# A change to a kernel

A Trainium2 kernel in raw Bass. Each change is traced through the code before it is run; then its result is given, and at the end why.

## The inputs

From the reference program:

~~~python
D_MODEL = 1024
BATCH = 1
SEQ = 256
DEPTH = 1
CHUNK = 64
N_META = 16
BLOCK = math.gcd(N_META, CHUNK)
N_MIXERS = 2
N_LAYERS_A = (DEPTH + N_MIXERS - 1) // N_MIXERS
N_LAYERS_B = DEPTH // N_MIXERS
EPS = 1e-6
D_FF = 2816
A_HEADS = 8
A_DK = D_MODEL // 2 // A_HEADS
A_DV = D_MODEL // A_HEADS
A_CONV = 4
A_QK = A_HEADS * A_DK
A_V = A_HEADS * A_DV
A_COLS = 2 * A_QK + 2 * A_V + 2 * A_HEADS
B_HEADS = 8
B_DK = 128
B_DV = D_MODEL // B_HEADS
B_F = B_HEADS * B_DK
B_I = B_HEADS * B_DV
B_COLS = 2 * B_F + 2 * B_I
DEPTH_2 = 2
HEAD_DIM = 64
N_ATT_HEADS = 8
ATT_WIDTH = N_ATT_HEADS * HEAD_DIM
N_CONV_GROUPS = 8
CONV_WIDTH = 512
MIX_WIDTH = ATT_WIDTH + CONV_WIDTH
IN_COLS = 4 * ATT_WIDTH + 4 * CONV_WIDTH
CONV_K = 3
DILATED_CONFIGS = ((128, 1), (512, 4), (2048, 16))
NUM_BUCKETS = 32
MAX_DISTANCE = 1024
Q_BLOCK = 128
_drawn_inputs = setup_inputs
def setup_inputs(seed=0):
    out = dict(first_inputs(seed))
    for name, value in second_inputs(seed + 1).items():
        if name != "x":
            out[name + "_2"] = value
    return out
def setup_inputs(seed=0):
    import zlib
    import numpy as np
    out = dict(_drawn_inputs(seed))
    spreads = {}
    factors = {'a_conv_b': 3.932, 'rel_bias_2': 3.425, 'post_norm_g_2': 4.11}
    for name, (base, spread) in spreads.items():
        noise = np.random.default_rng([zlib.crc32(name.encode()), seed]).standard_normal(out[name].shape)
        drawn = base * np.exp(spread * noise) if base else spread * noise
        out[name] = __import__('jax').numpy.asarray(drawn.astype(out[name].dtype))
    for name, factor in factors.items():
        out[name] = (out[name] * factor).astype(out[name].dtype)
    return out
~~~

## The kernel

This version passes the check below. Parts that the changes do not touch are left out, as marked.

~~~python
from contextlib import ExitStack
from functools import partial
import numpy as np
import concourse.bass as bass
from concourse import mybir
F32 = mybir.dt.float32
F32R = mybir.dt.float32r
ALU = mybir.AluOpType
ACT = mybir.ActivationFunctionType
AX_X = mybir.AxisListType.X
P = 128
D = 1024
KT = D // P
S = 256
NMETA = 16
T = S + NMETA
DFF = 2816
NF = DFF // P
NH = 8
EPS = 1e-6
NEG = -1.0e30
CH = 1024
NB_FFN = 2 * NF + NF
NB_A = 25 + 8
NB_L = 40
NCHUNK = 2 * NB_FFN + NB_A + 2 * NB_L
NADA = 48
V_NG = 0
V_CW = V_NG + 48
V_CB = V_CW + 32
V_BADA = V_CB + 8
V_PRE = V_BADA + 48
V_POST = V_PRE + 16
V_CW2 = V_POST + 16
V_C = V_CW2 + 24
V_GB = V_C + 8
NVEC = V_GB + 2
C_ID = 0
C_ONE = C_ID + 128
C_MASK = C_ONE + 128
C_EH = C_MASK + 272
C_SEL = C_EH + 64
NCONST = C_SEL + 1024
def bucket_of(rel):
    n = np.abs(rel)
    nf = np.maximum(n, 1).astype(np.float32)
    large = 8 + (np.log(nf / np.float32(8)) / np.float32(np.log(1024 / 8)) * np.float32(8)).astype(np.int32)
    large = np.minimum(large, 15)
    return np.where(rel > 0, 16, 0) + np.where(n < 8, n, large)
# ... lines 50 to 62 left out
    mult = (np.abs(rel) <= 64).astype(np.float64) + (rel % 4 == 0) + (rel % 16 == 0)
# ... lines 64 to 66 left out
class Eng:
    def __init__(self, sem):
        self.sem, self.n, self.ops, self.seen = sem, 0, [], {}
    def wait(self, *marks):
        for m in marks:
            if m is not None and self.seen.get(id(m[0]), 0) < m[1]:
                self.seen[id(m[0])] = m[1]
                self.ops.append((None, m))
    def __call__(self, fn, *after):
        self.wait(*after)
        self.n += 1
        self.ops.append((fn, (self.sem, 1)))
        return (self.sem, self.n)
    def quiet(self, fn, *after):
        self.wait(*after)
        self.ops.append((fn, None))
    def dma(self, fn, mark, *after):
        self.wait(*after)
        self.ops.append((fn, (mark[0], 16)))
        return mark
    def replay(self, eng):
        for fn, m in self.ops:
            if fn is None:
                eng.wait_ge(m[0], m[1])
            elif m is None:
                fn()
            else:
                fn().then_inc(m[0], m[1])
def build(nc, xT, wst, wada, vec, cst, tab, rb, outT):
    ctx = ExitStack()
    with ctx:
        def sb(name, shape, dt=F32, c=ctx):
            return c.enter_context(nc.sbuf_tensor(name, shape, dt))
        def sem(name):
            return ctx.enter_context(nc.semaphore(name))
        NRAW, NW, NADR = 5, 5, 3
        raw = sb("raw", [P, NRAW, CH])
        w1 = sb("w1", [P, NW, CH], F32R)
        w2 = sb("w2", [P, NW, CH], F32R)
        hT = sb("hT", [P, KT, T])
        u1 = sb("u1", [P, KT, T], F32R)
        u2 = sb("u2", [P, KT, T], F32R)
        yg = sb("yg", [P, KT, T])
        sq = sb("sq", [P, 4, T])
        sqa = sb("sqa", [P, 3, T])
        sqg = sb("sqg", [P, 2, T])
        hyg = sb("hyg", [P, 2, T])
        wts = sb("wts", [P, 12])
        sums = sb("sums", [P, 12])
        msh = sb("msh", [P, 4])
        rst2 = sb("rst2", [P, 4])
        tmp = sb("tmp", [P, 4, T])
        vc = sb("vc", [P, NVEC])
        cs = sb("cs", [P, NCONST])
        gh = sb("gh", [P, 24])
        cact = sb("cact", [P, KT])
        mod = sb("mod", [P, 48])
        G2 = sb("G2", [P, 2, KT])
        GP2 = sb("GP2", [P, 2, KT])
        sst = sb("sst", [P, 4])
        rst = sb("rst", [P, 4])
        eps3 = sb("eps3", [P, 4])
        Bt = sb("Bt", [P, NH, 384])
        ps = ctx.enter_context(nc.psum_tensor("ps", [P, 8, 512], F32))
        se = {k: sem("s_" + k) for k in ("pe", "act", "dve", "pool")}
        pe, act, dve, pool = (Eng(se[k]) for k in ("pe", "act", "dve", "pool"))
        sp = Eng(None)
# ... lines 134 to 140 left out
        drt = nc.dram_tensor("bias_rows", [NH, 512], F32)
        m_vec = sp.dma(partial(nc.sync.dma_start, vc[:, :], vec), (s_in[2], 16))
        m_x = []
# ... lines 144 to 150 left out
        def load():
            c = st["load"]
            st["load"] += 1
            m = (s_raw[c % NRAW], 16 * (c // NRAW + 1))
            landed[c] = sp.dma(partial(nc.sync.dma_start, raw[:, c % NRAW, :], wst[c]), m, freed.get(c - NRAW))
        def advance(upto):
            while st["split"] <= min(upto, NCHUNK - 1):
                c = st["split"]
                st["split"] += 1
                while st["load"] < min(c + NRAW, NCHUNK):
                    load()
                r, a, b = raw[:, c % NRAW, :], w1[:, c % NW, :], w2[:, c % NW, :]
                m = act(partial(nc.scalar.copy, a, r), landed[c], used.get(c - NW))
                split[c] = freed[c] = dve(partial(nc.vector.tensor_tensor, b, r, a.bitcast(F32), ALU.subtract),
                                          m, landed[c], used.get(c - NW))
        def chunk(ahead=True):
            c = st["use"]
            st["use"] += 1
            if ahead:
                advance(c + NW - 1)
            pe.wait(split[c])
            return c
        def done_chunk(c, mark):
            used[c] = mark
        free = {b: None for b in range(8)}
        rot = [0]
        def take():
            b = rot[0] % 4
            rot[0] += 1
            return b
        def tile_products(out, c, kt, x1, x2, first, last, mark):
            o = (kt % 8) * P
            a, b = w1[:, c % NW, o:o + P], w2[:, c % NW, o:o + P]
            pe.quiet(partial(nc.tensor.matmul, out, a, x1, start=first, stop=False))
            pe.quiet(partial(nc.tensor.matmul, out, a, x2, start=False, stop=False))
            f = partial(nc.tensor.matmul, out, b, x1, start=False, stop=last)
            return pe(f) if mark else pe.quiet(f)
        HB = 3
        ready = []
        def head(x1, x2, n, high, low, order=range(KT), hook=None, nb=HB):
            c_ = [chunk(i == 0) for i in range(nb)]
            b_ = [take() for _ in range(nb)]
            pe.wait(*[free[b] for b in b_])
            if high is um1:
                warm(5)
            for i, kt in enumerate(order):
                if hook:
                    hook(i)
                o = kt * P
                pe.wait(high[kt])
                for b, c in zip(b_, c_):
                    for w in (w1, w2):
                        pe.quiet(partial(nc.tensor.matmul, ps[:, b, 0:n], w[:, c % NW, o:o + P], x1[:, kt, :],
                                         start=i == 0 and w is w1, stop=False))
                pe.wait(low[kt])
                for b, c in zip(b_, c_):
                    f = partial(nc.tensor.matmul, ps[:, b, 0:n], w1[:, c % NW, o:o + P], x2[:, kt, :], start=False,
                                stop=i == KT - 1)
                    if i < KT - 1:
                        pe.quiet(f)
                    else:
                        m = pe(f)
                        done_chunk(c, m)
                        ready.append((b, m))
        def block(x1, x2, n, mid=None):
            if ready:
                return ready.pop(0)
            b = take()
            c = chunk()
            pe.wait(free[b])
            for kt in range(KT):
                if mid and kt == KT - 2:
                    mid()
                m = tile_products(ps[:, b, 0:n], c, kt, x1[:, kt, :], x2[:, kt, :], kt == 0, kt == KT - 1,
                                  kt == KT - 1)
            done_chunk(c, m)
            return b, m
        def row_of_tiles(n_out, n_k, x1, x2, n, evac, after, paired=True):
            t = 0
            c = None
            if n_k == KT:
                head(x1, x2, n, *after)
                for j in range(n_out):
                    evac(j, *block(x1, x2, n, partial(early_sums, n, paired) if j == n_out - 1 else None))
                return
            for j in range(n_out):
                b = take()
                pe.wait(free[b])
                for kt in range(n_k):
                    if j == n_out - 1 and kt == n_k // 2:
                        early_sums(n, paired)
                    pe.wait(after[kt] if j == 0 else None)
                    if t % 8 == 0:
                        c = chunk()
                    end = t % 8 == 7 or kt == n_k - 1
                    m = tile_products(ps[:, b, 0:n], c, t, x1[:, kt, :], x2[:, kt, :], kt == 0, kt == n_k - 1, end)
                    if t % 8 == 7:
                        done_chunk(c, m)
                    t += 1
                evac(j, b, m)
        ad = {"load": 0, "use": 0}
        sb_acc, sb_adr = {}, []
        ada_used, ada_land, acc_m = {}, {}, {}
        def ada_load():
            k = ad["load"]
            ad["load"] += 1
            adr = sb_adr[k // 24]
            ada_land[k] = sp.dma(partial(nc.sync.dma_start, adr[:, k % NADR, :], wada[k]),
                                 (s_ada[k % NADR], 16 * (k // NADR + 1)), ada_used.get(k - NADR))
        def ada_step(acc, guard=None):
            k = ad["use"]
            ad["use"] += 1
            kt, third = (k % 24) // 3, k % 3
            a, w, c = acc[:, 1024 * third:1024 * third + 1024], sb_adr[k // 24][:, k % NADR, :], cact[:, kt:kt + 1]
            if kt == 0:
                m = dve(partial(nc.vector.tensor_scalar, a, w, c, None, ALU.mult), ada_land[k], m_cact, guard)
            else:
                m = dve(partial(nc.vector.scalar_tensor_tensor, a, w, c, a, ALU.mult, ALU.add), ada_land[k],
                        acc_m[third])
            ada_used[k] = acc_m[third] = m
            if ad["load"] % 24:
                ada_load()
        def ada_sums(l, acc):
            b = 4
            for n in range(24):
                ad_q.append((l, n, b, partial(nc.tensor.matmul, ps[:, b, 256 + n:257 + n], acc[:, 128 * n:128 * n + 128],
                                              ones[:, 0:1], start=True, stop=True)))
        def warm(count):
            pe.wait(free[4], m_cst)
            for _ in range(count):
                pe.quiet(partial(nc.tensor.matmul, ps[:, 4, 0:128], ones, ones, start=True, stop=True))
        def fill(count):
            for _ in range(min(count, len(ad_q))):
                l, n, b, f = ad_q.pop(0)
                if n == 0:
                    pe.wait(free[b], *acc_m.values())
                if n < 23:
                    pe.quiet(f)
                else:
                    ad["done"] = (l, b, pe(f))
        def ada_bias():
            if "done" in ad:
                l, b, m = ad.pop("done")
                free[b] = mod_m[l] = dve(partial(nc.vector.tensor_tensor, mod[:, 24 * l:24 * l + 24], ps[:, b, 256:280],
                                                 vc[:, V_BADA + 24 * l:V_BADA + 24 * l + 24], ALU.add), m, m_vec)
        ad_q = []
        mod_m = {}
        sqr, sgr, hyr = [None] * 4, [None] * 2, [None] * 2
        state = {"sqi": 0}
        def tok_tiles(n):
            return [(0, 128), (128, 256)] + ([(256, 272)] if n == T else [])
        def sum_tiles(n):
            return [(16, 144), (144, 272), (0, 16)] if n == T else [(0, 128), (128, 256)]
        SUM_Y, SUM_G, SUM_C = (0, 2, 4), (1, 3, 5), (0, 1, 2)
        def column_sums(bank, src, n, w, cols, first, last, *after):
            pe.wait(*after, free[bank] if first else None)
            tt = sum_tiles(n)
            nw = w[1] - w[0]
            for j, (a, e) in enumerate(tt):
                f = partial(nc.tensor.matmul, ps[0:e - a, bank, cols[j]:cols[j] + nw], src[:, a:e],
                            wts[:, w[0]:w[1]], start=(first and j == 0), stop=last, skip_group_check=True)
                m = pe(f) if j == len(tt) - 1 else pe.quiet(f)
            return m
        W_ONE, W_TWO = (0, 1), (1, 2)
        def evac_tile(src, n, off, k, gain, gw, after, paired):
            i, i2 = state["sqi"] % 4, state["sqi"] % 2
            state["sqi"] += 1
            h, y = hT[:, k, off:off + n], yg[:, k, 0:n]
            to_yg = partial(nc.scalar.mul, y, src, gain)
            if k == 0:
                state["ya"] = act(partial(nc.scalar.activation, sqa[:, 0, 0:n], src, ACT.Square), after,
                                  state.get("early"))
                if paired:
                    state["ga"] = act(partial(nc.scalar.activation, sqa[:, 1, 0:n], src, ACT.Square, scale=gain))
                my = act(to_yg, after)
                if paired:
                    state["ca"] = dve(partial(nc.vector.tensor_tensor, sqa[:, 2, 0:n], y, h, ALU.mult), my,
                                      state.get("early"))
            elif k < KT - 1:
                q = act(partial(nc.scalar.activation, sq[:, i, 0:n], src, ACT.Square), after, sqr[i])
                sqr[i] = state["ya"] = pool(partial(nc.gpsimd.tensor_tensor, sqa[:, 0, 0:n], sqa[:, 0, 0:n],
                                                    sq[:, i, 0:n], ALU.add), q, state["ya"])
                if paired:
                    q = act(partial(nc.scalar.activation, sqg[:, i2, 0:n], src, ACT.Square, scale=gain), sgr[i2])
                    sgr[i2] = state["ga"] = pool(partial(nc.gpsimd.tensor_tensor, sqa[:, 1, 0:n], sqa[:, 1, 0:n],
                                                         sqg[:, i2, 0:n], ALU.add), q, state["ga"])
                my = act(to_yg, after)
                if paired:
                    c = dve(partial(nc.vector.tensor_tensor, hyg[:, i2, 0:n], y, h, ALU.mult), my, hyr[i2])
                    hyr[i2] = state["ca"] = dve(partial(nc.vector.tensor_tensor, sqa[:, 2, 0:n], sqa[:, 2, 0:n],
                                                        hyg[:, i2, 0:n], ALU.add), c, state["ca"])
            else:
                q = act(partial(nc.scalar.activation, sq[:, i, 0:n], src, ACT.Square), after, sqr[i])
                if ad_q:
                    fill(2)
                else:
                    warm(2)
                c = None
                if paired:
                    sqr[i] = column_sums(7, sq[:, i, :], n, gw, SUM_Y, False, True, q)
                    c = dve(partial(nc.vector.scalar_tensor_tensor, hyg[:, i2, 0:n], src, gain, h, ALU.mult,
                                    ALU.mult), q, hyr[i2])
                    hyr[i2] = state["sum_c"] = column_sums(5, hyg[:, i2, :], n, W_TWO, SUM_C, False, True, c)
                else:
                    sqr[i] = column_sums(7, sq[:, i, :], n, W_ONE, SUM_Y, False, True, q)
                state["sum"] = sqr[i]
                my = act(to_yg, after, c)
            return my
        def early_sums(n, paired):
            m = column_sums(7, sqa[:, 0, :], n, W_ONE, SUM_Y, True, False, state["ya"])
            if paired:
                column_sums(7, sqa[:, 1, :], n, W_ONE, SUM_G, False, False, state["ga"])
                m = column_sums(5, sqa[:, 2, :], n, W_TWO, SUM_C, True, False, state["ca"])
            state["early"] = m
        def spread(bank, n, col, m):
            for j, (a, e) in enumerate(sum_tiles(n)):
                mm = pe(partial(nc.tensor.matmul, ps[:, bank, a:e], col[0:e - a, j:j + 1].broadcast_to([e - a, P]),
                                cs[0:e - a, C_ID:C_ID + e - a], start=True, stop=True), m, free[bank])
            return mm
        def rms_broadcast(n):
            tt = sum_tiles(n)
            nt = len(tt)
            m = dve(partial(nc.vector.tensor_scalar, sst[:, 0:2], ps[:, 7, 0:4:2], EPS, None, ALU.add),
                    state["sum"], state.get("pow"))
            if nt == 3:
                m = dve(partial(nc.vector.tensor_scalar, sst[0:16, 2:3], ps[0:16, 7, 4:5], EPS, None, ALU.add))
            free[7] = m
            m = state["pow"] = pool(partial(nc.gpsimd.tensor_tensor, rst[:, 0:nt], sst[:, 0:nt], eps3[:, 0:nt],
                                            ALU.pow), m, m_eps, state.get("bc"))
            if ad_q:
                fill(2)
            else:
                warm(3)
            state["bc"] = spread(6, n, rst, m)
            ada_bias()
            return state["bc"]
        def rms_pair(n):
            nt = len(sum_tiles(n))
            m = dve(partial(nc.vector.tensor_scalar, sst[:, 0:2], ps[:, 7, 0:4:2], EPS, None, ALU.add),
                    state["sum"], state.get("pow"))
            if nt == 3:
                m = dve(partial(nc.vector.tensor_scalar, sst[0:16, 2:3], ps[0:16, 7, 4:5], EPS, None, ALU.add))
            m1 = state["pow"] = pool(partial(nc.gpsimd.tensor_tensor, rst[:, 0:nt], sst[:, 0:nt], eps3[:, 0:nt],
                                             ALU.pow), m, m_eps, state.get("bc"))
            mc = dve(partial(nc.vector.tensor_copy, sums[:, 0:4], ps[:, 7, 0:4]))
            if nt == 3:
                mc = dve(partial(nc.vector.tensor_copy, sums[0:16, 4:6], ps[0:16, 7, 4:6]))
            free[7] = mc
            mc = dve(partial(nc.vector.tensor_copy, sums[:, 6:8], ps[:, 5, 0:2]), state["sum_c"])
            if nt == 3:
                mc = dve(partial(nc.vector.tensor_copy, sums[0:16, 8:9], ps[0:16, 5, 2:3]))
            free[5] = mc
            if ad_q:
                fill(4)
            else:
                warm(4)
            r1 = spread(6, n, rst, m1)
            rows = [P, P, 16]
            dve.wait(mc, m1)
            for j in range(nt):
                p = rows[j]
                g, c = SUM_G[j], 6 + SUM_C[j]
                mt = dve(partial(nc.vector.scalar_tensor_tensor, sst[0:p, j:j + 1], sums[0:p, g:g + 1],
                                 rst[0:p, j:j + 1], sums[0:p, c:c + 1], ALU.mult, ALU.add))
            dve.wait(mt)
            for j in range(nt):
                p = rows[j]
                mt = dve(partial(nc.vector.scalar_tensor_tensor, msh[0:p, j:j + 1], sst[0:p, j:j + 1],
                                 rst[0:p, j:j + 1], msh[0:p, j:j + 1], ALU.mult, ALU.add), state.get("pow2"))
            mt = dve(partial(nc.vector.tensor_scalar, msh[:, 0:nt], msh[:, 0:nt], EPS, None, ALU.max), mt)
            m2 = state["pow2"] = pool(partial(nc.gpsimd.tensor_tensor, rst2[:, 0:nt], msh[:, 0:nt], eps3[:, 0:nt],
                                              ALU.pow), mt, state.get("bc2"))
            if ad_q:
                fill(3)
            else:
                warm(3)
            r2 = spread(5, n, rst2, m2)
            ada_bias()
            state["bc"], state["bc2"] = r1, r2
            return r1, r2
        tmpr = [None] * 4
        ustate = {"use": None}
        um, um1 = {}, {}
        def normalise(n, off, gain, shift, r_mark, h_marks, extra=None, step=None, bank=6):
            out = []
            for k in range(KT):
                i = k % 4
                if step:
                    step(k)
                m = dve(partial(nc.vector.scalar_tensor_tensor,
                    tmp[:, i, 0:n], hT[:, k, off:off + n], gain(k), ps[:, bank, 0:n], ALU.mult, ALU.mult),
                    r_mark, h_marks[k], tmpr[i], extra)
                last = m
                if shift is None:
                    a = act(partial(nc.scalar.copy, u1[:, k, 0:n], tmp[:, i, 0:n]), m, ustate["use"])
                    out.append((k, i, a, None))
                else:
                    a = act(partial(nc.scalar.activation, u1[:, k, 0:n], tmp[:, i, 0:n], ACT.Identity,
                                                                  bias=shift(k)), m, ustate["use"])
                    out.append((k, i, a, shift(k)))
                um1[k] = a
                if k >= 1:
                    low(out, n)
            free[bank] = last
            low(out, n)
            return None
        def add_and_normalise(n, off, ygm, hm, gain, shift, extra=None):
            r1, r2 = rms_pair(n)
            mul, res = {}, {}
            def scaled(k):
                if k < KT:
                    mul[k] = dve(partial(nc.vector.tensor_tensor, yg[:, k, 0:n], yg[:, k, 0:n], ps[:, 6, 0:n],
                                         ALU.mult), r1, ygm[k])
                    if k == KT - 1:
                        free[6] = mul[k]
            def added(k):
                if k < KT:
                    eng, e = (dve, nc.vector) if k in (0, 4) else (pool, nc.gpsimd)
                    res[k] = eng(partial(e.tensor_tensor, hT[:, k, off:off + n], hT[:, k, off:off + n],
                                         yg[:, k, 0:n], ALU.add), mul[k], hm[k])
            def step(k):
                if k == 0:
                    for kk in range(2):
                        scaled(kk)
                        added(kk)
                scaled(k + 2)
                added(k + 2)
            normalise(n, off, gain, shift, r2, res, extra, step, 5)
            return [res[k] for k in range(KT)]
        def low(out, n):
            k, i, a, s = out.pop(0)
            if s is None:
                m = dve(partial(nc.vector.tensor_tensor, u2[:, k, 0:n], tmp[:, i, 0:n],
                                                        u1[:, k, 0:n].bitcast(F32), ALU.subtract), a)
            else:
                m = dve(partial(nc.vector.scalar_tensor_tensor, u2[:, k, 0:n], tmp[:, i, 0:n], s,
                                                               u1[:, k, 0:n].bitcast(F32), ALU.add,
                                                               ALU.subtract), a)
            tmpr[i] = m
            um[k] = m
        def sums_of(n, off, h_marks, np_=5):
# ... lines 492 to 510 left out
            state["early"] = column_sums(7, sqa[:, 0, :], n, W_ONE, SUM_Y, True, False, acc, m_wts)
            state["sum"] = sqr[c] = column_sums(7, sq[:, c, :], n, W_ONE, SUM_Y, False, True, m)
            return rms_broadcast(n)
        for _ in range(3):
# ... lines 515 to 517 left out
        dve.wait(m_sst)
        m_th = act(partial(nc.scalar.activation, tmp[:, 0, 0:8], vc[:, V_C:V_C + 8], ACT.Tanh, scale=0.5), m_vec)
        m_t = dve(partial(nc.vector.scalar_tensor_tensor, tmp[:, 1, 0:8], tmp[:, 0, 0:8], 1.0, vc[:, V_C:V_C + 8],
                                                         ALU.add, ALU.mult), m_th, m_vec)
        m_cact = dve(partial(nc.vector.tensor_scalar, cact[:, :], tmp[:, 1, 0:8], 0.5, None, ALU.mult), m_t)
        for i, g in enumerate((1, 5)):
            m_gh = dve(partial(nc.vector.tensor_scalar, gh[:, 8 * i:8 * i + 8],
                                                                vc[:, V_NG + 8 * g:V_NG + 8 * g + 8],
                                                                0.5, None, ALU.mult))
        tmpr[0] = tmpr[1] = m_cact
        dve(partial(nc.vector.memset, wts[:, :], 1.0 / D))
        m_wts = dve(partial(nc.vector.memset, wts[:, 1:2], 2.0 / D), (dve.sem, dve.n))
        def gain_weight(stage, g):
            c = 3 + 2 * stage
            dve(partial(nc.vector.scalar_tensor_tensor, wts[:, c:c + 1], g, 1.0 / D, g, ALU.mult, ALU.mult),
                (dve.sem, dve.n))
            return (c - 1, c + 1)
        w_ffn = [gain_weight(0, gh[:, 7:8]), gain_weight(1, gh[:, 15:16])]
        w_mix = [gain_weight(2, vc[:, V_NG + 31:V_NG + 32])]
        pe.wait(m_cst)
        rbs = sb("rbs", [32, 8])
        ygf = yg[:, :, :].rearrange("p k t -> p (k t)")
        tb, brow = ygf[0:32, 0:1024], ygf[0:8, 1088:1600]
        m_sel = sp.dma(partial(nc.sync.dma_start, cs[0:8, C_SEL:NCONST], cst[0:8, C_SEL:NCONST]), (s_in[1], 16))
        m_msk = sp.dma(partial(nc.sync.dma_start, cs[:, C_MASK:C_EH + 64], cst[:, C_MASK:C_EH + 64]),
# ... lines 543 to 545 left out
        def bias_rows():
            b = take()
            m = pe(partial(nc.tensor.matmul, ps[0:8, b, 0:512], rbs[:, :], tb[:, 0:512], start=True, stop=True),
                   m_tb, m_rb, free[b])
            m = free[b] = dve(partial(nc.vector.tensor_tensor, brow, ps[0:8, b, 0:512], tb[0:8, 512:1024],
                                                              ALU.add), m)
            dst = bass.AP(tensor=drt, offset=0, ap=[[512, NH], [1, 512]])
            return m, sp.dma(partial(nc.sync.dma_start, dst, brow), (s_in[5], 16), m)
        def bias_tile(h, w):
            src = bass.AP(tensor=drt, offset=512 * h, ap=[[1, P], [1, 384]])
            return sp.dma(partial(nc.sync.dma_start, Bt[:, h, :], src), (s_in[5], 32 + 16 * h), w)
        br_m = {}
        def ffn(n, gh_of, guard, hm, off, gw):
            fx = ExitStack()
            h1 = sb(f"h1_{n}", [P, NF, n], F32R, fx)
            h2 = sb(f"h2_{n}", [P, NF, n], F32R, fx)
            sb_acc[n] = sb(f"acc_{n}", [P, 3072], F32, fx)
            sb_adr.append(sb(f"adr_{n}", [P, NADR, CH], F32, fx))
            hf = sb(f"hf_{n}", [P, 2, n], F32, fx)
            si = sb(f"si_{n}", [P, 2, n], F32, fx)
            fx.close()
            x1, x2 = u1[:, :, 0:n], u2[:, :, 0:n]
            pend = []
            hfr = [None, None]
            hmk = {}
            acc = sb_acc[n]
            act.wait(guard)
            dve.wait(guard)
            sp.wait(guard)
            for _ in range(NADR):
                ada_load()
            def finish():
                j, m = pend.pop(0)
                i = j % 2
                a = act(partial(nc.scalar.copy, h1[:, j, :], hf[:, i, :]), m)
                hmk[j] = hfr[i] = dve(partial(nc.vector.tensor_tensor, h2[:, j, :], hf[:, i, :],
                                                                 h1[:, j, :].bitcast(F32), ALU.subtract), a)
            head(x1, x2, n, um1, um, nb=2 if n == T else HB)
            for j in range(NF):
                i = j % 2
                if j:
                    ada_step(acc)
                if j == 8 and n == T:
                    br_m.update(zip("md", bias_rows()))
                bg, mg = block(x1, x2, n)
                s = free[bg] = act(partial(nc.scalar.activation, si[:, i, :], ps[:, bg, 0:n], ACT.Silu), mg, hfr[i])
                bu, mu = block(x1, x2, n)
                m = free[bu] = dve(partial(nc.vector.tensor_tensor, hf[:, i, :], si[:, i, :], ps[:, bu, 0:n],
                                                                   ALU.mult), s, mu, hfr[i])
                pend.append((j, m))
                if len(pend) > 1:
                    finish()
            ustate["use"] = mu
            finish()
            act.wait(br_m["d"], m_gh)
            def evac(j, b, mk):
                if j < 3:
                    ada_step(acc)
                if j == 5:
                    ada_sums(0 if n == T else 1, acc)
                    fill(15)
                free[b] = ygm[j] = evac_tile(ps[:, b, 0:n], n, off, j, gh_of(j), gw, mk, True)
            ygm = {}
            row_of_tiles(KT, NF, h1, h2, n, evac, hmk)
            return ygm
        def add_back(n, off, ygm, hm):
            r = rms_broadcast(n)
            res, mul = {}, {}
            def add(k):
                eng, e = (pool, nc.gpsimd) if k in (1, 3, 5) else (dve, nc.vector)
                res[k] = eng(partial(e.tensor_tensor, hT[:, k, off:off + n], hT[:, k, off:off + n],
                                     yg[:, k, 0:n], ALU.add), mul[k], hm[k])
            for k in range(KT):
                mul[k] = dve(partial(nc.vector.tensor_tensor, yg[:, k, 0:n], yg[:, k, 0:n], ps[:, 6, 0:n],
                                     ALU.mult), r, ygm[k])
                if k:
                    add(k - 1)
            free[6] = mul[KT - 1]
            add(KT - 1)
            return [res[k] for k in range(KT)]
        def vg(i):
            return lambda k: vc[:, V_NG + 8 * i + k:V_NG + 8 * i + k + 1]
        hm = m_x
# ... lines 629 to 633 left out
        ygm = ffn(T, lambda j: gh[:, j:j + 1], None, hm, 0, w_ffn[0])
        hm = add_and_normalise(T, 0, ygm, hm, vg(2), None)
        m_G = {}
# ... lines 637 to 643 left out
        SW = sb("SW", [P, 2, 416], F32, ax)
        og = sb("og", [P, NH, S], F32, ax)
        y1 = sb("y1", [P, NH, S], F32R, ax)
        y2 = sb("y2", [P, NH, S], F32R, ax)
# ... lines 648 to 656 left out
        x1, x2 = u1[:, :, :], u2[:, :, :]
        mz = dve(partial(nc.vector.memset, zp[:, :, 0:3], 0.0))
        act.wait((dve.sem, dve.n))
        head(x1, x2, T, um1, um)
        b, m = block(x1, x2, T)
# ... lines 662 to 682 left out
        gm = {}
        def log_gates(stage):
            if stage == 0:
                m = dve(partial(nc.vector.tensor_scalar, fx_, fx_, vc[0:8, V_GB + 1:V_GB + 2], None, ALU.add), m_f0)
# ... lines 687 to 724 left out
        def gate_block(h):
            b, m = block(x1[:, :, 16:T], x2[:, :, 16:T], S)
            ogm[h] = free[b] = act(partial(nc.scalar.activation, og[:, h, :], ps[:, b, 0:S], ACT.Tanh, scale=0.5), m)
# ... lines 728 to 736 left out
        COL = [(0, 0, 256, 128), (256, 112, 256, 128), (400, 240, 256, 16)]
        swm, yw = {}, {}
# ... lines 739 to 789 left out
        def output(h, m_r):
            bb, half = 4 + h % 2, h // nh_
            np_ = nh_ * (half + 1)
            mb = pe(partial(nc.tensor.matmul, ps[:, bb, 0:S], cs[0:np_, C_SEL + 128 * h:C_SEL + 128 * h + 128],
                            rows[0:np_, 2 + half, :], start=True, stop=True), m_r, free[bb])
            m = free[bb] = dve(partial(nc.vector.scalar_tensor_tensor,
                numT[:, h, 0:S], numT[:, h, 0:S], 0.5, ps[:, bb, 0:S], ALU.mult, ALU.mult), mb, numm[h])
            m = dve(partial(nc.vector.scalar_tensor_tensor,
                og[:, h, :], og[:, h, :], 1.0, numT[:, h, 0:S], ALU.add, ALU.mult), m, ogm[h])
            a = act(partial(nc.scalar.copy, y1[:, h, :], og[:, h, :]), m)
            pend_y.append((h, a))
            yw1[h] = a
            if len(pend_y) > 1:
                low_y()
        def low_y():
            h, a = pend_y.pop(0)
            yw[h] = dve(partial(nc.vector.tensor_tensor, y2[:, h, :], og[:, h, :], y1[:, h, :].bitcast(F32),
                                ALU.subtract), a)
        pend_y, yw1 = [], {}
# ... lines 809 to 827 left out
        low_y()
        ygm = {}
        def last_outputs(i):
            if i == 3:
                output(4, m_r1)
                output(5, m_r1)
            elif 4 <= i < 6:
                output(i + 2, m_r1)
            elif i == 6:
                low_y()
        def evac_mix(gain, gw, ygm, paired=True):
            def evac(j, b, mk_):
                free[b] = ygm[j] = evac_tile(ps[:, b, 0:S], S, 16, j, gain(j), gw, mk_, paired)
            return evac
        row_of_tiles(KT, KT, y1, y2, S, evac_mix(vg(3), w_mix[0], ygm), (yw1, yw, range(KT), last_outputs))
        hm = add_and_normalise(S, 16, ygm, hm, vg(4), None)
        guard = (pe.sem, pe.n)
        ygm = ffn(S, lambda j: gh[:, 8 + j:9 + j], guard, hm, 16, w_ffn[1])
        def layer_gains(l):
            dve.wait(mod_m[l])
            m_G = dve(partial(nc.vector.scalar_tensor_tensor,
                G2[:, l, :], mod[:, 24 * l + 8:24 * l + 16], 1.0, vc[:, V_PRE + 8 * l:V_PRE + 8 * l + 8],
                ALU.add, ALU.mult))
            m_G = dve(partial(nc.vector.tensor_tensor,
                GP2[:, l, :], mod[:, 24 * l + 16:24 * l + 24], vc[:, V_POST + 8 * l:V_POST + 8 * l + 8], ALU.mult))
            return m_G, gain_weight(3, GP2[:, l, 7:8]) if l == 0 else None
        def layer(l, ygm, hm):
            hm = add_and_normalise(S, 16, ygm, hm, lambda k: G2[:, l, k:k + 1],
                                   lambda k: mod[:, 24 * l + k:24 * l + k + 1], m_G[l][0])
            if l == 0:
                m_G[1] = layer_gains(1)
            ygm = {}
            lx = ExitStack()
            qk = sb(f"qk{l}", [P, 8, S], F32, lx)
            Vt = sb(f"Vt{l}", [P, 2, 512], F32, lx)
            sg = sb(f"sg{l}", [P, 4, S], F32, lx)
            Sb = sb(f"Sb{l}", [P, 2, 2, S], F32, lx)
            PT = sb(f"PT{l}", [P, 2, 2, S], F32, lx)
# ... lines 866 to 868 left out
            cw_ = sb(f"cw{l}", [P, 5, S], F32, lx)
            m1 = sb(f"m1{l}", [P, 8, S], F32R, lx)
            m2 = sb(f"m2{l}", [P, 8, S], F32R, lx)
            lx.close()
            pool.wait((pe.sem, pe.n))
            g = (pe.sem, pe.n)
            act.wait(g)
            dve.wait(g)
            act.wait((dve.sem, dve.n))
            dve.wait((act.sem, act.n))
            x1, x2 = u1[:, :, 0:S], u2[:, :, 0:S]
            qm, ex, nrm, ptm, mx, mx1 = {}, {}, {}, {}, {}, {}
# ... lines 881 to 903 left out
            def silu2(dst, b, m, w, wr=None):
                a = act(partial(nc.scalar.activation, w, ps[:, b, 0:S], ACT.Tanh, scale=0.5), m, wr)
                q = free[b] = dve(partial(nc.vector.scalar_tensor_tensor, dst, w, 1.0, ps[:, b, 0:S], ALU.add,
                                                                         ALU.mult), a)
                return q
# ... lines 909 to 928 left out
            def weights2(h):
                i = h % 2
                r_ = dve(partial(nc.vector.reciprocal, st_[:, i, 4:6], st_[:, i, 2:4]), ex[h])
                for t in range(2):
                    nrm[h] = pool(partial(nc.gpsimd.tensor_scalar, Sb[:, i, t, :], Sb[:, i, t, :],
                                         st_[:, i, 4 + t:5 + t], None, ALU.mult), r_)
# ... lines 935 to 946 left out
            def values(h):
# ... lines 948 to 953 left out
                if hp:
                    k = h // 2
                    dve.wait(mx.get(k - 2))
                    m = free[6] = dve(partial(nc.vector.scalar_tensor_tensor,
                        at[:, k % 2, :], sg[:, k, :], 0.5, ps[:, 6, S - 1::-1], ALU.mult, ALU.mult), mo, sgm[k])
                    todo.append(partial(split_mix, k, at[:, k % 2, :], m))
            def split_mix(k, src, m):
                a = act(partial(nc.scalar.copy, m1[:, k, :], src), m)
                mx1[k] = a
                mx[k] = pool(partial(nc.gpsimd.tensor_tensor, m2[:, k, :], src, m1[:, k, :].bitcast(F32),
                                     ALU.subtract), a)
                return mx[k]
# ... lines 966 to 969 left out
            def split_conv(j, m):
                cm["x"] = split_mix(4 + j, cw_[:, 2, :], m)
            wr = None
            first = [2 * h for h in range(NH)]
            for at_ in range(21):
# ... lines 975 to 996 left out
                elif part == 1:
                    cm["cu"] = free[b] = dve(partial(nc.vector.tensor_tensor, cu[:, 1:S + 1], cw_[:, 0, :],
                                                     ps[:, b, 0:S], ALU.mult), m, cm["u"], cm.get("t"))
                    m = dve(partial(nc.vector.tensor_scalar, cw_[:, 1, :], cu[:, 0:S], cwt(0), None, ALU.mult),
                            cm["cu"])
                    m = dve(partial(nc.vector.scalar_tensor_tensor, cw_[:, 1, :], cu[:, 1:S + 1], cwt(1),
                                    cw_[:, 1, :], ALU.mult, ALU.add), m)
                    cm["t"] = dve(partial(nc.vector.scalar_tensor_tensor, cw_[:, 1, :], cu[:, 2:S + 2], cwt(2),
                                          cw_[:, 1, :], ALU.mult, ALU.add), m)
                elif part == 2:
                    cm["b"] = free[b] = dve(partial(nc.vector.scalar_tensor_tensor, cw_[:, 2, :], cw_[:, 1, :], 0.5,
                                                    ps[:, b, 0:S], ALU.mult, ALU.mult), m, cm["t"], cm.get("x"))
                else:
                    dve.wait(cm.get("p"))
                    wr = silu2(cw_[:, 3, :], b, m, cw_[:, 4, :], wr)
                    m = cm["p"] = pool(partial(nc.gpsimd.tensor_tensor, cw_[:, 2, :], cw_[:, 2, :], cw_[:, 3, :],
                                               ALU.mult), wr, cm["b"])
                    cm["x"] = None
                    todo.append(partial(split_conv, j, m))
            ustate["use"] = (pe.sem, pe.n)
            row_of_tiles(KT, KT, m1, m2, S, evac_mix(lambda j: GP2[:, l, j:j + 1], m_G[l][1], ygm, l == 0),
                         (mx1, mx, (0, 1, 2, 4, 5, 6, 7, 3)), l == 0)
            return ygm, hm
        m_G[0] = layer_gains(0)
        ygm, hm = layer(0, ygm, hm)
        ygm, hm = layer(1, ygm, hm)
        hm = add_back(S, 16, ygm, hm)
        for i, (a, e) in enumerate(((0, 3), (3, 6), (6, 8))):
            m = sp.dma(partial(nc.sync.dma_start, outT[:, a:e, :], hT[:, a:e, 16:T]), (s_out, 16 * (i + 1)),
                       *hm[a:e])
        sp.wait(m)
        with nc.Block() as blk:
            @blk.sync
            def _(e):
                sp.replay(e)
            @blk.tensor
            def _(e):
                pe.replay(e)
            @blk.vector
            def _(e):
                dve.replay(e)
            @blk.scalar
            def _(e):
                act.replay(e)
            @blk.gpsimd
            def _(e):
                pool.replay(e)
def kernel(x, meta_tokens, norm_gains, ffn_w_in, ffn_w_out, a_w_in, a_conv_w, a_conv_b, a_gate_b, a_w_out,
# ... lines 1045 to 1048 left out
    A = np.asarray
    def cols(w):
        w = A(w)
        n = w.shape[1] // P
        return w.reshape(KT, P, n, P).transpose(2, 1, 0, 3).reshape(n, P, CH)
    def tiles(w):
        w = A(w)
        k = w.shape[0] // P
        t = w.reshape(k, P, KT, P).transpose(2, 0, 1, 3).reshape(k * KT // 8, 8, P, P)
        return t.transpose(0, 2, 1, 3).reshape(-1, P, CH)
    def ffn_chunks(i):
        g = cols(A(ffn_w_in)[0, i])
        gu = np.stack([g[:NF], g[NF:]], 1).reshape(2 * NF, P, CH)
        return [gu, tiles(A(ffn_w_out)[0, i])]
# ... lines 1063 to 1080 left out
    def col(v):
        v = A(v)
        return v.reshape(-1, P).T
# ... lines 1084 to 1094 left out
    aps = [nc.dram_tensor(k, list(v.shape), F32, kind="ExternalInput").ap() for k, v in arrays.items()]
    out = nc.dram_tensor("outT", [P, KT, S], F32, kind="ExternalOutput").ap()
# ... lines 1097 to 1101 left out
~~~

## The check

Each version is built for the chip and then run in the instruction-level simulator with its race detector on. The run must end, and the outputs must be finite and agree with the reference within bounds. A version can fail by a data race, a semaphore race, a deadlock, NaN or inf, wrong values, a read of memory that it has not written, or a refusal by the build. The simulator fills memory that was never written with NaN and refuses most reads of bytes that still belong to an earlier tile.

## Change 1, to the kernel above

~~~diff
--- before.py
+++ after.py
@@ -111,7 +111,8 @@
         sqa = sb("sqa", [P, 3, T])
         sqg = sb("sqg", [P, 2, T])
         hyg = sb("hyg", [P, 2, T])
-        wts = sb("wts", [P, 12])
+        wts = sb("wts", [P, 24])
+        dz = sb("dz", [P, 256], F32R)
         sums = sb("sums", [P, 12])
         msh = sb("msh", [P, 4])
         rst2 = sb("rst2", [P, 4])
@@ -192,7 +193,7 @@
             b_ = [take() for _ in range(nb)]
             pe.wait(*[free[b] for b in b_])
             if high is um1:
-                warm(5)
+                dense(6)
             for i, kt in enumerate(order):
                 if hook:
                     hook(i)
@@ -231,7 +232,7 @@
             if n_k == KT:
                 head(x1, x2, n, *after)
                 for j in range(n_out):
-                    evac(j, *block(x1, x2, n, partial(early_sums, n, paired) if j == n_out - 1 else None))
+                    evac(j, *block(x1, x2, n, partial(early_sums, n, paired) if late or j == n_out - 1 else None))
                 return
             for j in range(n_out):
                 b = take()
@@ -279,6 +280,10 @@
             pe.wait(free[4], m_cst)
             for _ in range(count):
                 pe.quiet(partial(nc.tensor.matmul, ps[:, 4, 0:128], ones, ones, start=True, stop=True))
+        def dense(count):
+            pe.wait(free[4], m_dz)
+            for _ in range(count):
+                pe.quiet(partial(nc.tensor.matmul, ps[:, 4, 0:256], dz[:, 0:128], dz[:, :], start=True, stop=True))
         def fill(count):
             for _ in range(min(count, len(ad_q))):
                 l, n, b, f = ad_q.pop(0)
@@ -312,56 +317,66 @@
                 m = pe(f) if j == len(tt) - 1 else pe.quiet(f)
             return m
         W_ONE, W_TWO = (0, 1), (1, 2)
+        late = []
         def evac_tile(src, n, off, k, gain, gw, after, paired):
             i, i2 = state["sqi"] % 4, state["sqi"] % 2
             state["sqi"] += 1
             h, y = hT[:, k, off:off + n], yg[:, k, 0:n]
             to_yg = partial(nc.scalar.mul, y, src, gain)
-            if k == 0:
+            last = k == KT - 1
+            pooled = not paired or gw
+            if k == 0 and pooled:
                 state["ya"] = act(partial(nc.scalar.activation, sqa[:, 0, 0:n], src, ACT.Square), after,
                                   state.get("early"))
                 if paired:
                     state["ga"] = act(partial(nc.scalar.activation, sqa[:, 1, 0:n], src, ACT.Square, scale=gain))
-                my = act(to_yg, after)
-                if paired:
-                    state["ca"] = dve(partial(nc.vector.tensor_tensor, sqa[:, 2, 0:n], y, h, ALU.mult), my,
-                                      state.get("early"))
-            elif k < KT - 1:
+            else:
                 q = act(partial(nc.scalar.activation, sq[:, i, 0:n], src, ACT.Square), after, sqr[i])
+            if not pooled:
+                w = (W_MIX + 2 * k, W_MIX + 2 * k + 2)
+                def row_sums():
+                    sqr[i] = state["sum"] = column_sums(7, sq[:, i, :], n, w, SUM_Y, k == 0, last, q)
+                if not last:
+                    late.append(row_sums)
+            elif 0 < k and not last:
                 sqr[i] = state["ya"] = pool(partial(nc.gpsimd.tensor_tensor, sqa[:, 0, 0:n], sqa[:, 0, 0:n],
                                                     sq[:, i, 0:n], ALU.add), q, state["ya"])
                 if paired:
                     q = act(partial(nc.scalar.activation, sqg[:, i2, 0:n], src, ACT.Square, scale=gain), sgr[i2])
                     sgr[i2] = state["ga"] = pool(partial(nc.gpsimd.tensor_tensor, sqa[:, 1, 0:n], sqa[:, 1, 0:n],
                                                          sqg[:, i2, 0:n], ALU.add), q, state["ga"])
+            if not last:
                 my = act(to_yg, after)
-                if paired:
+                if paired and k == 0:
+                    state["ca"] = dve(partial(nc.vector.tensor_tensor, sqa[:, 2, 0:n], y, h, ALU.mult), my,
+                                      state.get("early"))
+                elif paired:
                     c = dve(partial(nc.vector.tensor_tensor, hyg[:, i2, 0:n], y, h, ALU.mult), my, hyr[i2])
                     hyr[i2] = state["ca"] = dve(partial(nc.vector.tensor_tensor, sqa[:, 2, 0:n], sqa[:, 2, 0:n],
                                                         hyg[:, i2, 0:n], ALU.add), c, state["ca"])
+                return my
+            c = None
+            if not paired:
+                warm(2)
+                sqr[i] = state["sum"] = column_sums(7, sq[:, i, :], n, W_ONE, SUM_Y, False, True, q)
             else:
-                q = act(partial(nc.scalar.activation, sq[:, i, 0:n], src, ACT.Square), after, sqr[i])
-                if ad_q:
-                    fill(2)
+                state["early"] = column_sums(5, sqa[:, 2, :], n, W_TWO, SUM_C, True, False, state["ca"])
+                if pooled:
+                    sqr[i] = state["sum"] = column_sums(7, sq[:, i, :], n, gw, SUM_Y, False, True, q)
                 else:
-                    warm(2)
-                c = None
+                    row_sums()
+                c = dve(partial(nc.vector.scalar_tensor_tensor, hyg[:, i2, 0:n], src, gain, h, ALU.mult,
+                                ALU.mult), q, hyr[i2])
+                hyr[i2] = state["sum_c"] = column_sums(5, hyg[:, i2, :], n, W_TWO, SUM_C, False, True, c)
+            return act(to_yg, after, c)
+        def early_sums(n, paired):
+            while late:
+                late.pop(0)()
+            if "ya" in state:
+                column_sums(7, sqa[:, 0, :], n, W_ONE, SUM_Y, True, False, state.pop("ya"))
+                state["early"] = (pe.sem, pe.n)
                 if paired:
-                    sqr[i] = column_sums(7, sq[:, i, :], n, gw, SUM_Y, False, True, q)
-                    c = dve(partial(nc.vector.scalar_tensor_tensor, hyg[:, i2, 0:n], src, gain, h, ALU.mult,
-                                    ALU.mult), q, hyr[i2])
-                    hyr[i2] = state["sum_c"] = column_sums(5, hyg[:, i2, :], n, W_TWO, SUM_C, False, True, c)
-                else:
-                    sqr[i] = column_sums(7, sq[:, i, :], n, W_ONE, SUM_Y, False, True, q)
-                state["sum"] = sqr[i]
-                my = act(to_yg, after, c)
-            return my
-        def early_sums(n, paired):
-            m = column_sums(7, sqa[:, 0, :], n, W_ONE, SUM_Y, True, False, state["ya"])
-            if paired:
-                column_sums(7, sqa[:, 1, :], n, W_ONE, SUM_G, False, False, state["ga"])
-                m = column_sums(5, sqa[:, 2, :], n, W_TWO, SUM_C, True, False, state["ca"])
-            state["early"] = m
+                    state["early"] = column_sums(7, sqa[:, 1, :], n, W_ONE, SUM_G, False, False, state["ga"])
         def spread(bank, n, col, m):
             for j, (a, e) in enumerate(sum_tiles(n)):
                 mm = pe(partial(nc.tensor.matmul, ps[:, bank, a:e], col[0:e - a, j:j + 1].broadcast_to([e - a, P]),
@@ -401,9 +416,9 @@
                 mc = dve(partial(nc.vector.tensor_copy, sums[0:16, 8:9], ps[0:16, 5, 2:3]))
             free[5] = mc
             if ad_q:
-                fill(4)
+                fill(3)
             else:
-                warm(4)
+                dense(4)
             r1 = spread(6, n, rst, m1)
             rows = [P, P, 16]
             dve.wait(mc, m1)
@@ -420,10 +435,7 @@
             mt = dve(partial(nc.vector.tensor_scalar, msh[:, 0:nt], msh[:, 0:nt], EPS, None, ALU.max), mt)
             m2 = state["pow2"] = pool(partial(nc.gpsimd.tensor_tensor, rst2[:, 0:nt], msh[:, 0:nt], eps3[:, 0:nt],
                                               ALU.pow), mt, state.get("bc2"))
-            if ad_q:
-                fill(3)
-            else:
-                warm(3)
+            dense(6)
             r2 = spread(5, n, rst2, m2)
             ada_bias()
             state["bc"], state["bc2"] = r1, r2
@@ -470,11 +482,10 @@
                                          yg[:, k, 0:n], ALU.add), mul[k], hm[k])
             def step(k):
                 if k == 0:
-                    for kk in range(2):
-                        scaled(kk)
-                        added(kk)
-                scaled(k + 2)
-                added(k + 2)
+                    scaled(0)
+                    added(0)
+                scaled(k + 1)
+                added(k + 1)
             normalise(n, off, gain, shift, r2, res, extra, step, 5)
             return [res[k] for k in range(KT)]
         def low(out, n):
@@ -527,13 +538,14 @@
         tmpr[0] = tmpr[1] = m_cact
         dve(partial(nc.vector.memset, wts[:, :], 1.0 / D))
         m_wts = dve(partial(nc.vector.memset, wts[:, 1:2], 2.0 / D), (dve.sem, dve.n))
-        def gain_weight(stage, g):
-            c = 3 + 2 * stage
-            dve(partial(nc.vector.scalar_tensor_tensor, wts[:, c:c + 1], g, 1.0 / D, g, ALU.mult, ALU.mult),
+        m_dz = dve(partial(nc.vector.tensor_copy, dz[:, :], hT[:, 0, 0:256]), m_x[0])
+        W_MIX = 6
+        def gain_weight(c, g, n=1):
+            dve(partial(nc.vector.scalar_tensor_tensor, wts[:, c + 1:c + 2 * n:2], g, 1.0 / D, g, ALU.mult, ALU.mult),
                 (dve.sem, dve.n))
-            return (c - 1, c + 1)
-        w_ffn = [gain_weight(0, gh[:, 7:8]), gain_weight(1, gh[:, 15:16])]
-        w_mix = [gain_weight(2, vc[:, V_NG + 31:V_NG + 32])]
+            return (c, c + 2)
+        w_ffn = [gain_weight(2, gh[:, 7:8]), gain_weight(4, gh[:, 15:16])]
+        gain_weight(W_MIX, vc[:, V_NG + 24:V_NG + 32], KT)
         pe.wait(m_cst)
         rbs = sb("rbs", [32, 8])
         ygf = yg[:, :, :].rearrange("p k t -> p (k t)")
@@ -603,7 +615,7 @@
                     ada_step(acc)
                 if j == 5:
                     ada_sums(0 if n == T else 1, acc)
-                    fill(15)
+                    fill(21)
                 free[b] = ygm[j] = evac_tile(ps[:, b, 0:n], n, off, j, gh_of(j), gw, mk, True)
             ygm = {}
             row_of_tiles(KT, NF, h1, h2, n, evac, hmk)
@@ -835,11 +847,11 @@
                 output(i + 2, m_r1)
             elif i == 6:
                 low_y()
-        def evac_mix(gain, gw, ygm, paired=True):
+        def evac_mix(gain, ygm, paired=True):
             def evac(j, b, mk_):
-                free[b] = ygm[j] = evac_tile(ps[:, b, 0:S], S, 16, j, gain(j), gw, mk_, paired)
+                free[b] = ygm[j] = evac_tile(ps[:, b, 0:S], S, 16, j, gain(j), None, mk_, paired)
             return evac
-        row_of_tiles(KT, KT, y1, y2, S, evac_mix(vg(3), w_mix[0], ygm), (yw1, yw, range(KT), last_outputs))
+        row_of_tiles(KT, KT, y1, y2, S, evac_mix(vg(3), ygm), (yw1, yw, range(KT), last_outputs))
         hm = add_and_normalise(S, 16, ygm, hm, vg(4), None)
         guard = (pe.sem, pe.n)
         ygm = ffn(S, lambda j: gh[:, 8 + j:9 + j], guard, hm, 16, w_ffn[1])
@@ -850,10 +862,12 @@
                 ALU.add, ALU.mult))
             m_G = dve(partial(nc.vector.tensor_tensor,
                 GP2[:, l, :], mod[:, 24 * l + 16:24 * l + 24], vc[:, V_POST + 8 * l:V_POST + 8 * l + 8], ALU.mult))
-            return m_G, gain_weight(3, GP2[:, l, 7:8]) if l == 0 else None
+            if l == 0:
+                gain_weight(W_MIX, GP2[:, l, :], KT)
+            return m_G
         def layer(l, ygm, hm):
             hm = add_and_normalise(S, 16, ygm, hm, lambda k: G2[:, l, k:k + 1],
-                                   lambda k: mod[:, 24 * l + k:24 * l + k + 1], m_G[l][0])
+                                   lambda k: mod[:, 24 * l + k:24 * l + k + 1], m_G[l])
             if l == 0:
                 m_G[1] = layer_gains(1)
             ygm = {}
@@ -1014,7 +1028,7 @@
                     cm["x"] = None
                     todo.append(partial(split_conv, j, m))
             ustate["use"] = (pe.sem, pe.n)
-            row_of_tiles(KT, KT, m1, m2, S, evac_mix(lambda j: GP2[:, l, j:j + 1], m_G[l][1], ygm, l == 0),
+            row_of_tiles(KT, KT, m1, m2, S, evac_mix(lambda j: GP2[:, l, j:j + 1], ygm, l == 0),
                          (mx1, mx, (0, 1, 2, 4, 5, 6, 7, 3)), l == 0)
             return ygm, hm
         m_G[0] = layer_gains(0)
~~~

### Trace

1. The hunks in order.
 - `wts` grows to 24 columns and `dz` [P, 256] F32R is new.
 - `head` calls `dense(6)` in place of `warm(5)`.
 - `row_of_tiles` passes `early_sums` as `mid` whenever `late` is non-empty.
 - `dense` is new: matmuls into bank 4, columns 0:256.
 - `evac_tile` and `early_sums` are rewritten. The mixer's row sums are deferred through `late` to bank 7, and the first bank 5 sum moves into the last evacuation.
 - In `rms_pair`, `fill(4)`/`warm(4)` becomes `fill(3)`/`dense(4)`, and `fill(3)`/`warm(3)` becomes an unconditional `dense(6)`.
 - The `step` lookahead drops from two to one.
 - `gain_weight` takes a column and a count; `W_MIX` is 6; `m_dz` is new.
 - `fill(15)` becomes `fill(21)`. `evac_mix`, `layer_gains` and `m_G` lose the weight pair.

2. Space at the first `ffn`, in bytes per partition.
 - raw, w1, w2 take 61440; hT, u1, u2, yg 34816; sq, sqa, sqg, hyg 11968; wts 96; dz 1024; sums, msh, rst2 80; tmp 4352.
 - vc 808, cs 6464, gh to eps3 496, Bt 12288, rbs 32. Together these make 133864.
 - `h1` and `h2` 47872, `acc` 12288, `adr` 12288, `hf` and `si` 4352 make 76800.
 - The sum is 210664. The Trainium skill's SBUF page gives about 208 KiB usable, so about 2,200 remain before any rounding. The mixer's allocations are partly left out, so that total cannot be formed.

3. Weights. `gain_weight(2, ...)` writes column 3 and returns (2, 4); `gain_weight(4, ...)` writes 5. With c = 6 and n = 8 the slice is 7:22:2, eight columns (7 to 21), matching the eight gains in `vc[:, V_NG + 24:V_NG + 32]`. Even columns keep 1/D from the memset. The layer 0 overwrite from `GP2` follows DVE work that waited on PE marks later than the mixer's sums. The new values reach PE through `act.wait((dve.sem, dve.n))` and the later marks of `layer`.

4. Is `dz` written before use? `m_dz` copies `hT[:, 0, 0:256]` after `m_x[0]`, and `dense` waits on `m_dz`. The loads behind `m_x` are left out; `hm = m_x` with `h_marks[k]` shows the list indexed per k. Stationary [128, 128] and moving [128, 256] are both F32R, and the 256 fp32 outputs fit half a bank.

5. Deferred sums in the mixer, n = 256. `head` fills `ready` with three blocks, so j = 0, 1, 2 return early and `mid` is not run; `late` holds k = 0, 1, 2. At j = 3 `mid` runs at kt = 6 and flushes those three. At j = 4 it flushes k = 3, and at j = 7 it flushes k = 6; the last evacuation then calls `row_sums()` itself.
 - Is a `sq` slot overwritten too soon? k = 4 reuses k = 0's slot and waits on `sqr[i]`, which the flush at j = 3 has set. Each closure holds its own `i`, `w`, `k`, `q`.
 - The k = 0 sum starts with columns 0:2 and clears the bank's bits; tile two overwrites columns 2:4 where bits are clear, and later k add. `rms_pair` copies columns 0:4, with the weighted sums at 1 and 3 as `SUM_G` expects.

6. The pooled paths. In `ffn`, `ya` is set at k = 0, updated to k = 6, and popped by `early_sums` at j = 7. Layer 1 is unpaired and does the same. `sqa[:, 2, :]` is summed at the last evacuation after `ca`, with `free[5]` waited because `first` is true, and the next writer waits on `early`. In `step`, k = 0 makes `res[0]` and `res[1]`, k = 6 makes `res[7]`, so each `res[k]` exists when `normalise` asks for it.

7. Does `ad_q` drain? `ada_sums` queues 24 at j = 5; `fill(21)` leaves 3; the last evacuation of a paired stage no longer fills. `rms_pair` runs `fill(3)`, so n = 23 is issued there and `ad["done"] = (l, b, pe(f))` is set with b = 4. The old counts 15 + 2 + 4 + 3 ended in the second slot, where nothing writing bank 4 followed before `ada_bias()`.

8. Now what follows on PE before that read? After `fill(3)` comes `r1 = spread(6, n, rst, m1)`, then `dense(6)`, then `r2`, and only then is `ada_bias()` emitted on DVE. Does `dense` wait for the bias read? Its line is `pe.wait(free[4], m_dz)`, but `free[4]` becomes the bias mark only inside `ada_bias`, later. So at this point it names an older access.

9. Does the DVE read wait for `dense`? `ada_bias` reads `ps[:, b, 256:280]` after `m`, the mark of the 24th fill, and `m_vec`. The `dense` matmuls are `pe.quiet` and add no mark. DVE's preceding instructions wait on `mc`, `m1` and `pow2`; none waits on `r1` or `r2` before the bias. PE's `r2` spread waits on `m2`, but it stands after `dense`. Neither direction is ordered.

10. Are the two close in time? Once `m1` lands, PE runs three spread tiles (n = 272) and then six 256-column matmuls into bank 4. DVE in the same span runs three products, three more, one max, then reads bank 4. Both start from `m1`, so overlap is plausible.
 - The bytes differ, 0:256 against 256:280, so no value is damaged by address. The Trainium skill's PSUM page states that a TensorE write and a VectorE read of one bank × quadrant collide even at disjoint columns, and that guarding must be by bank.
 - It recurs after the second `ffn`, in `layer(0)`.

11. Other `dense` and `warm` calls. In `head`, `dense(6)` comes after `ada_bias` has set `free[4]`, so it waits for the read. After the mixer, `ad_q` is empty, no "done" is pending, and `free[4]` covers `output`'s reads of bank 4. The unpaired `warm(2)` meets no pending bias.

12. Weighing. Sums, weights, slots and marks trace to right values, and no wait cycle appears. The one fault is the `dense(6)` in `rms_pair` writing bank 4 while `ada_bias` may read it, first met after the first `ffn`. It is unordered on every schedule, though the bytes are disjoint, which leaves some room for a pass. The forecast is a PSUM bank conflict reported as a data race.

Verdict before the run: it fails with a data race (chance of passing: 30 in 100).

### Result

The version failed with a data race.

~~~text
PsumBankConflict: PSUM bank conflict (core 0): DVE READ(ps) and the earlier PE WRITE(ps) both use PSUM bank 4, partitions 0-31, and nothing orders them: the earlier instruction is PE instruction #1651 and engine DVE is only synchronized with PE instructions through #1642.
Prior Instruction I-2411 :  PE Matmult out=[dt.float32@ps_set+2048:[[4096, 128], [1, 256]]] in=[dt.float32r@dz_set:[[256, 128], [1, 256]], dt.float32r@dz_set:[[256, 128], [1, 128]]] start_tensor_calc=True stop_tensor_calc=True tile_size=(128, 128) tile_position=(0, 0) 
Current Instruction I-7944 : DVE TensorTensor wait:S[s_pe]>=84 out=[dt.float32@mod_set:[[48, 128], [1, 24]]] in=[dt.float32@ps_set+2304:[[4096, 128], [1, 24]], dt.float32@vc_set+88:[[202, 128], [1, 24]]] op=AluOpType.add  update:S[s_dve]++1
  F
~~~

## Trying a fix

Steps 8 to 10 found this: in `rms_pair`, PE #1651 is a `dense(6)` matmul into bank 4, and the DVE read I-7944 in `ada_bias` is synchronized only through #1642. `ada_bias()` must be emitted first, so that the unchanged wait on `free[4]` names it.

~~~diff
--- before.py
+++ after.py
@@ -436,7 +436,7 @@
             m2 = state["pow2"] = pool(partial(nc.gpsimd.tensor_tensor, rst2[:, 0:nt], msh[:, 0:nt], eps3[:, 0:nt],
                                               ALU.pow), mt, state.get("bc2"))
+            ada_bias()
             dense(6)
             r2 = spread(5, n, rst2, m2)
-            ada_bias()
             state["bc"], state["bc2"] = r1, r2
             return r1, r2
~~~

`ada_bias` now sets `free[4]` before `dense(6)` takes its wait, so all six matmuls follow the read of bank 4. The read needs only the 24th fill and earlier DVE work, all independent of `dense`, so no wait cycle forms. No space or count changes. The main risk is a second fault hidden behind the first, in the deferred sums or in left-out uses of bank 4; both traced clean where printed. Chance of passing: 84 in 100.

The patched version passed the check.

The run confirms that the moved `ada_bias()` orders the bias read before `dense(6)`, and that no second fault hid behind it in the simulator; the patched version was not run on a chip. The patch cures the fault. It gives up one overlap: with a bias pending, `dense(6)` waits for the bias add and so can no longer run beside the DVE products that precede it. The printed lines show no other place to mend.

## Why change 1 failed

The deciding rule is on the Trainium skill's PSUM page: accesses of two engines must be ordered per bank × quadrant, even at disjoint columns. Before the change, `if ad_q: fill(3)` protected these lines, since nothing wrote bank 4 between the last fill and the bias.

If the accesses overlap on a chip, the same page gives `PSUM_COLLISION`, status 1004 and mostly wrong reads, so `mod` could be harmed.

The trace in hindsight. Steps 8 and 9 decided it: `free[4]` does not yet name the bias read at `dense`, and the bias read waits only for the fill mark. Step 10's three spread tiles plus six matmuls equal 1651 − 1642 = 9, which the message confirms.

Two details are false, though neither decides. Step 8 says that `free[4]` names an older access, but on the printed lines it is still `None` at the first `rms_pair`; where the fault recurs, after the second `ffn`, it does hold an older mark. Step 11 says that `dense(6)` in `head` comes after `ada_bias` has set `free[4]`, but at the first `ffn`'s `head` no bias has run; that call is harmless because no bias is pending.

The first result settles step 12's doubt whether disjoint bytes might be let through: they are not. The failing run stopped before the recurrence after the second `ffn`. The patched version ran through that place with the read ordered first and passed.

Step 4 rests partly on the left-out loads behind `m_x`. Step 11 rests on printed uses of bank 4 only, since attention and mixer lines are left out.

To carry over. When filler matmuls are added or made unconditional on a PSUM bank that also holds pending results, check that they wait for the evacuating read (here, that `free` already names it) or that the read waits for them, and compare by bank and quadrant rather than by column.
